# A change to a kernel

A Trainium2 kernel in raw Bass. Each change is traced through the code before it is run; then its result is given, and at the end why.

## The inputs

From the reference program:

~~~python
D_MODEL = 1024
BATCH = 1
SEQ = 512
DEPTH = 2
HG_HEADS = 4
HG_DIM = 128
HG_WIDTH = HG_HEADS * HG_DIM
HG_CHUNK = 64
NSA_HEADS = 8
NSA_KV_HEADS = 2
NSA_GROUP = NSA_HEADS // NSA_KV_HEADS
NSA_DIM = 64
NSA_WIDTH = NSA_HEADS * NSA_DIM
NSA_KV_WIDTH = NSA_KV_HEADS * NSA_DIM
CMP_LEN = 32
CMP_STRIDE = 16
CMP_HIDDEN = 256
SLC_LEN = 64
SLC_TOP = 16
SLC_QBLOCK = 32
WINDOW = 512
SWA_QBLOCK = 128
N_BRANCH = 3
MIX_WIDTH = HG_WIDTH + NSA_WIDTH
D_FF = ((8 * D_MODEL + 3 * 256 - 1) // (3 * 256)) * 256
ROPE_THETA = 10000.0
RMS_EPS = 1e-6
NEG = -1e30
FORCED_SCORE = 1e9
IN_SPLITS = (HG_WIDTH, HG_WIDTH, HG_WIDTH, HG_WIDTH, NSA_WIDTH,
             NSA_KV_WIDTH, NSA_KV_WIDTH, NSA_KV_WIDTH, NSA_KV_WIDTH, NSA_KV_WIDTH, NSA_KV_WIDTH,
             NSA_HEADS * N_BRANCH)
IN_WIDTH = sum(IN_SPLITS)
IN_SPLIT_POINTS = tuple(int(v) for v in np.cumsum(IN_SPLITS)[:-1])
DEPTH_2 = 1
HEAD_DIM = 64
FOX_HEADS = 8
FOX_WIDTH = FOX_HEADS * HEAD_DIM
DIFF_HEADS = 4
def setup_inputs(seed=0):
    out = dict(first_inputs(seed))
    for name, value in second_inputs(seed + 1).items():
        if name != "x":
            out[name + "_2"] = value
    return out
def setup_inputs(seed=0):
    import zlib
    import numpy as np
    out = dict(_drawn_inputs(seed))
    spreads = {}
    factors = {'hg_lb_logits': 5.621,
     'q_gain': 4.261,
     'k_gain': 4.115,
     'cmp_pe_k': 3.168,
     'g_mix_2': 3.455,
     'b_fgate_2': 4.58,
     'lambda_q2_2': 3.255,
     'lambda_k2_2': 8.0,
     'g_diff_sub_2': 7.875,
     'g_cross_2': 8.0,
     'g_mem_2': 8.0,
     'g_ffn_2': 2.915,
     'b_group_2': 8.0,
     'b_expert_2': 8.0,
     'g_final_2': 2.757}
    for name, (base, spread) in spreads.items():
        noise = np.random.default_rng([zlib.crc32(name.encode()), seed]).standard_normal(out[name].shape)
        drawn = base * np.exp(spread * noise) if base else spread * noise
        out[name] = __import__('jax').numpy.asarray(drawn.astype(out[name].dtype))
    for name, factor in factors.items():
        out[name] = (out[name] * factor).astype(out[name].dtype)
    return out
~~~

## The kernel

This version passes the check below. Parts that the changes do not touch are left out, as marked.

~~~python
from contextlib import ExitStack
import numpy as np
import concourse.bass as bass
from concourse import mybir
F32 = mybir.dt.float32
F32R = mybir.dt.float32r
BF16 = mybir.dt.bfloat16
I32 = mybir.dt.int32
ALU = mybir.AluOpType
ACT = mybir.ActivationFunctionType
AX = mybir.AxisListType
P = 128
T = 512
D = 1024
KO = D // P
QT = T // P
DEPTH = 2
HEADS = 8
CMP_N = (T - 32) // 16 + 1
FF = 2816
FFC = FF // P
RING = 4
MEM = 256
NEXP = 32
# ... lines 25 to 32 left out
T_WO = 34
T_FFI = 42
T_FFO = 86
T_LAYER = 108
# ... lines 37 to 39 left out
C_MIX, C_FFN, C_GN, C_QG, C_KG, C_PE, C_LB, NCOL = 0, 8, 16, 17, 18, 21, 85, 93
ARENA = 20480
# ... lines 42 to 50 left out
TWO_PI = 2 * np.pi
ROPES = 7
# ... lines 53 to 59 stand in the diff
    evac=20,
    f=4, ln=4, kd=4, kqexp=4, ediff=4, eexp=4, e=4, gram=16, at=16, qk=4,
    vh=4, vn=2,
    stat=ROPES, rrstd=ROPES, qn=ROPES, rot=ROPES, rope=ROPES,
    gatem=1, gate=1, gatet=1, gates=1,
    kz=1, dbuild=2, hid=2, kc=1, kce=1, vc=1, vcc=1,
# ... lines 66 to 73 stand in the diff
          w_gate, w_up, w_down, hm_dram, y_dram, out):
    ctx = ExitStack()
    with ctx:
        def sb(name, shape, dt=F32):
            return ctx.enter_context(nc.sbuf_tensor(name, shape, dt))
        PS = ctx.enter_context(nc.psum_tensor("PS", [P, 8, 512], F32))
        xT = sb("xT", [P, KO, T])
        def aliased(dt, *shapes):
            with ExitStack() as scope:
                return [scope.enter_context(nc.sbuf_tensor(name, shape, dt)) for name, shape in shapes]
        xh, xl = aliased(F32R, ("xh", [P, KO, T]), ("xl", [P, KO, T]))
        xraw = sb("xraw", [P, 2 * KO * T])
        xn = xraw[:, 0:KO * T].rearrange("p (a b) -> p a b", b=T)
        xr = xraw[:, KO * T:].rearrange("p (a b) -> p a b", b=T)
# ... lines 88 to 93 left out
        lcol = sb("lcol", [P, NCOL])
# ... lines 95 to 99 left out
        eps = sb("eps", [P, 4])
        grp = eps[:, 2:4]
        sq2 = sb("sq2", [P, 2, T])
        lnb = sb("lnb", [P, T])
        cos, sin = tabs[:, 0:T], tabs[:, T:2 * T]
        ones_d, ones_h, ones_64, rotm, ident = (mats[:, i * P:i * P + P] for i in range(5))
        valid0 = mats[:, 5 * P:5 * P + 1]
# ... lines 107 to 109 left out
        arena = sb("arena", [P, ARENA])
        def at_(off, *shape):
            n = int(np.prod(shape))
            assert off + n <= ARENA, (off, n)
            v = arena[:, off:off + n]
            if len(shape) == 2:
                v = v.rearrange("p (a b) -> p a b", b=shape[1])
            elif len(shape) == 3:
                v = v.rearrange("p (a b c) -> p a b c", b=shape[1], c=shape[2])
            elif len(shape) == 4:
                v = v.rearrange("p (a b c d) -> p a b c d", b=shape[1], c=shape[2], d=shape[3])
            return v
        kT = at_(3584, 4, T)
        qT = at_(5632, 4, T)
        mixT = at_(3584, 8, T)
# ... lines 125 to 131 left out
        VC = at_(19968, 2, 4, 64)
        E = at_(0, LEVELS, T)
        craw = at_(18944, 2, T)
# ... lines 135 to 140 stand in the diff
        memn = at_(12288, KO, MEM)
        merged = sga[:, 0:8, :]
        LOADED = dict(G=8192, U=12288, D=16384)
# ... lines 144 to 148 left out
        def low(w, k):
            return arena_r[:, LOADED[w] + 1024 * k:LOADED[w] + 1024 * k + 1024]
# ... lines 151 to 158 left out
        ftmp = sb("ftmp", [P, 2, T])
# ... lines 160 to 164 left out
        gtmp = sb("gtmp", [P, 8 * P])
        xs, = aliased(F32R, ("xs", [P, 2, 2, T]))
# ... lines 167 to 169 left out
        rstd = rrs[:, 0, :]
# ... lines 171 to 173 left out
        DB = ekb[:, :, :].rearrange("p (v a) (g s) -> p v a g s", a=2, g=2)
# ... lines 175 to 177 left out
        Lt = sb("Lt", [P, 2, 24])
        Rc = sb("Rc", [P, 24])
        gates = sb("gates", [P, QT, 24])
        oa = qg
        mixtok = ftmp[:, 0, :]
# ... lines 183 to 185 left out
        sems = {k: ctx.enter_context(nc.semaphore(k)) for k in EV}
# ... lines 187 to 191 left out
        a_ch = ctx.enter_context(nc.semaphore("a_ch"))
        v_ch = ctx.enter_context(nc.semaphore("v_ch"))
# ... lines 194 to 224 left out
        MS = {k: ctx.enter_context(nc.semaphore("m_" + k)) for k in (
            "go", "gx", "gy", "lgT", "lgs", "tr", "te", "hd", "lg", "rq", "rp", "A", "rk", "ro", "oh",
            "tb", "ti", "xt", "xea", "xev", "sl", "hm", "ht", "he", "hl", "yea", "yev", "gf", "fa", "fs", "ff",
            "useG", "useU", "useD", "highG", "highU", "highD", "lowG", "lowU", "lowD")}
        MS.update({k: [ctx.enter_context(nc.semaphore(f"m_{k}{u}")) for u in range(n)]
                   for k, n in (("xg", 2), ("wG", 2), ("wU", 2), ("wD", 2), ("yd", 2), ("yg", QT))})
        def lin(i, u, mult=1, c=0):
# ... lines 232 to 246 left out
        def nth(name, l, n):
            return l * EV[name] + (n + CREDIT.get(name, 0))
        def nsa_items():
# ... lines 250 to 263 stand in the diff
                        n = P * (qt + 1)
                        sc = [(0, n, qr[:, h % 4, q], kz[:, br, g, 0:n]), (n - P, n, ident_b, causal_b)]
# ... lines 266 to 279 stand in the diff
            sc = [(0, n, q, kk)] + list(extra) + [(n - P, n, ident_b, causal_b)]
            return dict(kind=kind, n=n, sc=sc, nb=qt + 1, pv=pv, L=L)
        def block2_items():
            items = []
            for qt in range(QT):
                qs, n = slice(qt * P, qt * P + P), P * (qt + 1)
                this = []
                for h in range(8):
                    half = slice(64 * (h % 2), 64 * (h % 2) + 64)
                    pv = [(PS[:, 5, 64 * h:64 * h + 64], kb, fv[:, kb, 64 * h:64 * h + 64], kb == 0, kb == qt)
# ... lines 290 to 292 left out
                for i in range(4):
                    for c in range(2):
                        half = slice(64 * c, 64 * c + 64)
                        pv = [(PS[:, 6 + c, P * i:P * i + P], kb, dv[:, kb, P * i:P * i + P], kb == 0, kb == qt)
# ... lines 297 to 309 left out
        def cross_items(k0, t0):
            items = []
            for qt in range(QT):
                this = []
# ... lines 314 to 326 left out
        def number(items, k0=0, t0=0):
# ... lines 328 to 346 left out
        NSA = nsa_items()
        BL2 = block2_items()
        CROSS = cross_items(64, 72)
        LAG_T, LAG_V = 3, 4
        block = ctx.enter_context(nc.Block())
        @block.sync
        def _(sp):
# ... lines 354 to 366 left out
            sp.dma_start(par[:, 0:M_END], par_in).then_inc(sems["b_in"], 16)
            sp.dma_start(gtmp[:, 0:T].bitcast(I32), pos_in).then_inc(sems["b_in"], 16)
            sp.dma_start(memn[:, :, :], memT_in).then_inc(sems["b_in"], 16)
            load_tiles(PARAMS2_AT, NTILES)
            sp.wait_ge(sems["xs"], nth("xs", DEPTH, 8))
# ... lines 372 to 381 stand in the diff
                    if prev != "first":
                        load("D", i, u - 1, expert(-1))
# ... lines 384 to 427 left out
                                        ).then_inc(sems["split"], 1)
            def unsplit(base, t):
                pool.wait_ge(slot[t % RING], base * (16 // RING) + 16 * (t // RING + 1))
                pool.wait_ge(sems["split"], base + t)
                pool.sem_inc(sems["whi"], 1)
                pool.sem_inc(sems["split"], 1)
# ... lines 434 to 503 left out
        def _(act_e):
            def ln_exp_tables():
                if tables["set"] != "ln exp":
                    act_e.preload_act_table_set("natural_log_exp_and_others")
                tables["set"] = "ln exp"
            tables = {"set": None}
            def norm_rstd(l, n, hn, m, src=xT, w=T, bank=0):
                ln_exp_tables()
                for c in range(KO):
# ... lines 513 to 516 left out
                        act_e.wait_ge(sems["sqsum"], nth("sqsum", l, i - 1))
                    nc.scalar.activation(sq2[:, c % 2, 0:w], src[:, c, :], ACT.Square).then_inc(sems["sq"], 1)
                act_e.wait_ge(sems["sqsum"], nth("sqsum", l, 8 * n + 8))
                nc.scalar.activation(lnb[:, 0:w], PS[:, bank, 0:w], ACT.Ln, bias=eps[:, 0:1]).then_inc(a_ch, 1)
                act_e.wait_ge(a_ch, a_step())
                nc.scalar.activation(rstd[:, 0:w], lnb[:, 0:w], ACT.Exp, scale=-0.5).then_inc(sems["rstd"], 1)
                if m is not None:
# ... lines 524 to 529 stand in the diff
                return ch["base"] + ch["n"]
            def head_squares(l, h):
                if h >= 2:
                    act_e.wait_ge(sems["hst"], nth("hst", l, h - 1))
                nc.scalar.activation(sq2[:, h % 2, :], mixT[:, h, :], ACT.Square).then_inc(sems["hsq"], 1)
# ... lines 535 to 540 left out
            def evac(l, t):
# ... lines 542 to 552 left out
                    ins = rope_evac(l, t - 12, src, T)
                else:
# ... lines 555 to 561 stand in the diff
                elif kind == "feat":
                    evac(l, i)
# ... lines 564 to 609 left out
                                         ACT.Identity).then_inc(sems["gates"], 1)
                elif kind == "kz":
                    act_e.wait_ge(sems["rope"], nth("rope", l, 6))
                    act_e.wait_ge(sems["tile"], nth("tile", l, T_V + 2))
                    for br in range(2):
                        for g in range(2):
                            ins = nc.scalar.activation(kz[:, br, g, :], kr[:, br, :], ACT.Identity,
                                                       scale=grp[:, g:g + 1])
# ... lines 618 to 635 left out
                elif kind == "hn":
# ... lines 637 to 647 left out
                    nc.scalar.activation(lnb[:, :], PS[:, 2 + i % 2, :], ACT.Ln, bias=eps[:, 0:1]).then_inc(a_ch, 1)
                    act_e.wait_ge(a_ch, a_step())
                    nc.scalar.activation(rrs[:, i % 2, :], lnb[:, :], ACT.Exp, scale=-0.5).then_inc(sems["hrs"], 1)
                elif kind == "attention":
                    attend(l, NSA)
# ... lines 653 to 661 stand in the diff
            def step2(kind, i):
                l = DEPTH
                if kind == "norm":
# ... lines 665 to 733 left out
                        act_e.wait_ge(sems["tr"], nth("tr", l, it["t3"] + 1))
                        if it["sum3"]:
                            act_e.wait_ge(sems["pt"], nth("pt", l, it["t3"] + 1))
# ... lines 737 to 824 left out
            for qt in range(QT):
# ... lines 826 to 829 left out
                nc.scalar.activation(small[:, 4 + qt:5 + qt], small[:, qt:qt + 1], ACT.Ln, scale=1.0 / D,
                                           bias=eps[:, 0:1]).then_inc(a_ch, 1)
# ... lines 832 to 835 left out
        def _(v):
            ch = {"base": 0, "n": 0}
            def v_step():
                ch["n"] += 1
                return ch["base"] + ch["n"]
            def low_parts(l, m):
                for c in range(KO):
# ... lines 843 to 859 stand in the diff
                    low_parts(l, i)
                elif kind == "gate_h":
                    v.wait_ge(sems["evac"], nth("evac", l, i + 1))
                    nc.vector.tensor_scalar(ftmp[:, i % 2, :], kT[:, i, :], lcol[:, C_LB + 4 + i:C_LB + 5 + i],
                                                  lcol[:, C_LB + i:C_LB + i + 1], ALU.mult, ALU.add).then_inc(v_ch, 1)
# ... lines 865 to 932 left out
                elif kind == "dbuild":
                    v.wait_ge(sems["evac"], nth("evac", l, 19 + i))
                    for part in range(2):
                        for g in range(2):
                            for hf in range(2):
# ... lines 938 to 940 left out
                                dst = DB[64 * hf:64 * hf + 64, i, part, g, :].rearrange("p (s j) -> p s j", j=8)
# ... lines 942 to 969 left out
                elif kind == "hn":
                    v.wait_ge(sems["hrs"], nth("hrs", l, i + 1))
                    nc.vector.scalar_tensor_tensor(out=mixT[:, i, :], in0=mixT[:, i, :],
                                                         scalar=lcol[:, C_GN:C_GN + 1], in1=rrs[:, i % 2, :],
                                                         op0=ALU.mult, op1=ALU.mult).then_inc(v_ch, 1)
                    v.wait_ge(v_ch, v_step())
# ... lines 976 to 995 stand in the diff
                            v.wait_ge(sems["tile"], l * T_LAYER + j * 2 + (T_FFO + u - 1 + RING))
                            nc.vector.tensor_copy(xs[:, u, 0, :], act[:, j * 2 + u, :]).then_inc(sems["xsh"], 1)
                            v.wait_ge(sems["xsh"], l * FFC + j * 2 + (u + 1))
                            nc.vector.tensor_tensor(xs[:, u, 1, :], act[:, j * 2 + u, :], xs[:, u, 0, :], ALU.subtract
                                                    ).then_inc(sems["xs"], 1)
                    residual(l, 1, T_FFO + FFC)
            def step2(kind, i):
                l = DEPTH
                if kind == "norm":
                    n = NORMS2[i][0]
                    v.wait_ge(sems["rstd"], nth("rstd", l, n + 1))
                    for c in range(KO):
                        g = (M_MIX, M_MEM, M_CROSS, M_FFN)[i] + c
                        buf, src, w = (xr, xT, T) if i in (0, 2) else (memn, memn, MEM) if i == 1 else (xn, xT, T)
                        nc.vector.scalar_tensor_tensor(out=buf[:, c, :], in0=src[:, c, :], scalar=par[:, g:g + 1],
                                                       in1=rstd[:, 0:w], op0=ALU.mult, op1=ALU.mult
                                                       ).then_inc(sems["xr" if i in (0, 2) else "xn"], 1)
# ... lines 1013 to 1101 left out
                        v.wait_ge(sems["pt"], nth("pt", l, 72 + 20))
# ... lines 1103 to 1105 left out
            def by_head(x, d):
                return x.rearrange("p (h d) -> p h d", d=d)
# ... lines 1108 to 1116 left out
                nc.vector.sem_inc(sems["mixtok"], 1)
# ... lines 1118 to 1121 left out
                ins.then_inc(sems["ofree"], 1)
                v.wait_ge(sems["ofree"], nth("ofree", l, qt + 1))
# ... lines 1124 to 1132 left out
                                        ).then_inc(sems["mixtok"], 1)
                v.wait_ge(sems["mixtok"], nth("mixtok", l, 2 * qt + 2))
            def cross_combine(l, qt):
                nc.vector.reciprocal(Rc[:, 0:4], Lt[:, qt % 2, 0:4]).then_inc(v_ch, 1)
                v.wait_ge(v_ch, v_step())
                nc.vector.tensor_tensor(by_head(ftmp[:, 0, 0:256], 64), by_head(PS[:, 5, 0:256], 64),
                                              Rc[:, 0:4].unsqueeze(2).broadcast_to([P, 4, 64]), ALU.mult
                                              ).then_inc(v_ch, 1)
# ... lines 1141 to 1181 stand in the diff
                    if it and it["kind"] != "mix":
                        k = it["k"]
                        v.wait_ge(sems["sc"], nth("sc", l, k + 1))
# ... lines 1185 to 1188 left out
                                v.wait_ge(sems["tr"], nth("tr", l, it["t3"] + 1))
# ... lines 1190 to 1202 left out
                        v.wait_ge(sems["tr"], nth("tr", l, t + 1))
                        if "pv2" in it:
                            v.wait_ge(sems["pv"], nth("pv", l, it["pv2"] + 1))
# ... lines 1206 to 1219 left out
                                ins = nc.vector.tensor_copy(it["dst"], src)
                        else:
                            if it["kind"] == "cmp":
                                nc.vector.tensor_reduce(it["L"], Pr[it["k"] % 3][:, 0:P].rearrange(
                                    "p (h n) -> p h n", n=32), AX.X, ALU.add)
                            ins = nc.vector.tensor_copy(PTs[t % 2][:, 0:n], PS[:, 3 + t % 2, 0:n])
                        ins.then_inc(sems["pt"], 1)
                    it = items[s - LAG_V] if 0 <= s - LAG_V < len(items) else None
                    if it and "last" in it:
                        v.wait_ge(sems["pv"], nth("pv", l, it["k"] + 1))
                        if it["t"] >= 0:
                            v.wait_ge(sems["pt"], nth("pt", l, it["t"] + 1))
# ... lines 1232 to 1501 left out
        def _(pe):
            mm = nc.tensor.matmul
            def mm3(out, a, b, start, stop):
                mm(out, a[0], b[0], start=start, stop=False)
                mm(out, a[0], b[1], start=False, stop=False)
                return mm(out, a[1], b[0], start=False, stop=stop)
            def weights(t, cols):
                return whi[:, t % 2, cols], wlo[:, t % RING, cols]
            def feature_major(l, out, t, wait, wait_low=None):
                if wait is None:
                    for c in range(KO):
                        ins = mm3(out, weights(t, slice(c * P, c * P + P)), (xh[:, c, :], xl[:, c, :]),
                                  start=(c == 0), stop=(c == 7))
                    return ins
                for c in range(KO):
                    pe.wait_ge(sems["xh"], nth("xh", l, wait + c + 1))
                    for w in weights(t, slice(c * P, c * P + P)):
                        mm(out, w, xh[:, c, :], start=(c == 0 and w.name == whi.name), stop=False)
                for c in range(KO):
                    pe.wait_ge(sems["xn"], nth("xn", l, (wait if wait_low is None else wait_low) + c + 1))
# ... lines 1522 to 1528 stand in the diff
                    t = tile_of(i)
                    pe.wait_ge(sems["split"], nth("split", l, t + 1))
                    pe.wait_ge(sems["evac"], nth("evac", l, i - 1))
                    feature_major(l, PS[:, i % 2, :], t, 0 if i == 0 else None).then_inc(sems["tile"], 1)
# ... lines 1533 to 1535 left out
                    pe.wait_ge(sems["split"], nth("split", l, T_HI + i + 1))
# ... lines 1537 to 1545 left out
                    pe.wait_ge(sems["split"], nth("split", l, T_V + i + 1))
# ... lines 1547 to 1599 left out
                        pe.wait_ge(sems["gates"], nth("gates", l, 1))
# ... lines 1601 to 1604 left out
                            pe.wait_ge(sems["split"], nth("split", l, t + 1))
# ... lines 1606 to 1667 left out
                elif kind == "attention":
# ... lines 1669 to 1674 left out
                    pe.wait_ge(sems["rope"], nth("rope", l, 7))
                    attend(l, NSA)
# ... lines 1677 to 1694 stand in the diff
                        for u in range(4):
                            t = T_FFO + 1 + u
                            pe.wait_ge(sems["split"], l * T_LAYER + j * 4 + (t + 1))
                            pe.wait_ge(sems["xs"], l * EV["xs"] + j * 4 + (8 + 2 + u))
                            kouter(l, None, t, 9 + u, False, False)
                    kouter(l, T_FFO + FFC - 1, T_FFO + FFC - 1, 8 + FFC - 1, False, (l + 1, 0))
            def step2(kind, i):
# ... lines 1702 to 1710 left out
                    pe.wait_ge(sems["split"], nth("split", l, t + 1))
# ... lines 1712 to 1714 left out
                            pe.wait_ge(sems["xn"], nth("xn", l, 8 + c + 1))
# ... lines 1716 to 1731 left out
                        pe.wait_ge(sems["xn"], nth("xn", l, 16))
# ... lines 1733 to 1735 left out
                        pe.wait_ge(sems["split"], nth("split", l, t0 + q + 1))
# ... lines 1737 to 1763 left out
                    pe.wait_ge(sems["pt"], nth("pt", l, 72))
                    pe.wait_ge(sems["p"], nth("p", l, 64))
                    for c in range(8):
                        pe.wait_ge(sems["split"], nth("split", l, B_AB + c + 1))
# ... lines 1768 to 1774 left out
                elif kind == "kouter":
                    if i == 0:
                        pe.wait_ge(sems["ofree"], nth("ofree", l, 4))
                        for k in range(8):
                            kouter(l, B_WO + k, B_WO + k, k, k == 0, k == 7 and (l, 2))
                    else:
                        pe.wait_ge(sems["p"], nth("p", l, 80))
                        pe.wait_ge(sems["pt"], nth("pt", l, 72 + 20))
                        pe.wait_ge(sems["ofree"], nth("ofree", l, 8))
                        for k in range(2):
                            kouter(l, B_CO + k, B_CO + k, 8 + k, k == 0, k == 1 and (l, 3))
            def square_sum(l, n, c, bank=0, w=T):
# ... lines 1787 to 1806 stand in the diff
                    if it and it["kind"] != "mix":
                        k = it["k"]
# ... lines 1809 to 1811 left out
                            pe.wait_ge(sems["pt"], nth("pt", l, 72))
# ... lines 1813 to 1815 left out
                        ins.then_inc(sems["sc"], 1)
                    it = items[s - LAG_T] if 0 <= s - LAG_T < len(items) else None
                    if it:
                        t = it["t"]
# ... lines 1820 to 1835 stand in the diff
                        if it.get("first", 0):
                            pe.wait_ge(sems["ofree"], nth("ofree", l, it["first"]))
                        for o, b, rhs, start, stop in it["pv"]:
                            ins = mm(o, PTs[it["t"] % 2][:, b * P:b * P + P], rhs, start=start, stop=stop)
                        ins.then_inc(sems["pv"], 1)
# ... lines 1841 to 1852 left out
                pe.wait_ge(sems["xn"], nth("xn", DEPTH, 24 + c + 1))
# ... lines 1854 to 1962 left out
STEPS2 = (
# ... lines 1964 to 1969 left out
    + [("attention", 0), ("merge", 0), ("kouter", 0), ("norm", 2), ("feat", 34), ("feat", 35), ("cross", 0),
       ("kouter", 1), ("norm", 3)])
EARLY = 5
# ... lines 1973 to 1979 stand in the diff
    out = np.zeros((NTILES, P, 1024), np.float32)
    for l in range(DEPTH):
# ... lines 1982 to 2052 left out
        for j, br in enumerate((1, 2, 0)):
# ... lines 2054 to 2059 left out
def misc_weights(a):
    out = np.zeros((P, DEPTH, MISC), np.float32)
    for l in range(DEPTH):
        out[:, l, 0:192] = lhs_tile(a["w_in"][l][:, 3328:3352]).reshape(P, 192)
# ... lines 2064 to 2069 stand in the diff
    ang = np.arange(T, dtype=np.float32)[None, :] * freqs[np.arange(P) % half][:, None]
    p = np.arange(P)
# ... lines 2072 to 2090 left out
    for qt in range(QT):
# ... lines 2092 to 2101 left out
def kernel(**inputs):
# ... lines 2103 to 2107 left out
    arrays = {
# ... lines 2109 to 2114 left out
        "par_in": block2_params(a),
        "sel_in": np.ascontiguousarray(np.broadcast_to((np.arange(P)[:, None, None] == np.arange(8)[None, :, None]),
# ... lines 2117 to 2123 stand in the diff
           for k, x in arrays.items()}
    hm_dram = nc.dram_tensor("hm_dram", (T, D), F32, kind="Internal").ap()
# ... lines 2126 to 2130 left out
~~~

## The check

Each version is built for the chip and then run in the instruction-level simulator with its race detector on. The run must end, and the outputs must be finite and agree with the reference within bounds. A version can fail by a data race, a semaphore race, a deadlock, NaN or inf, wrong values, a read of memory that it has not written, or a refusal by the build. The simulator fills memory that was never written with NaN and refuses most reads of bytes that still belong to an earlier tile. The race detector takes semaphore waits and drains, with what follows from them, as order. Queue order serves between TensorE's matmuls and transposes, except in the row-tile case below; on another engine it does not order a compute instruction's write after an earlier compute instruction's read, whatever the distance. It also counts as data races, when nothing orders them, two engines on one PSUM bank and 32-partition quadrant, reads included; two matmuls from different row tiles of one tiling mode into one bank and quadrant; and two Pool instructions in which different Q7 cores both read or both write the same 16 partitions, the cores being counted from each operand's start partition. A wait on an engine's compute instruction covers its earlier compute instructions. Most reads of SBUF or PSUM bytes last written under another tensor's name are refused, padding included.

## Change 1, to the kernel above

~~~diff
--- before.py
+++ after.py
@@ -53,7 +53,7 @@
 EV = dict(
     tile=T_LAYER,
     whi=T_LAYER, split=T_LAYER,
-    sq=16, sqsum=16, rstd=2, xr=16, xh=16, xn=16,
+    sq=16, sqsum=9, rstd=2, xr=8, xh=16, xn=16,
     xs=30, xsh=FFC,
     res=14, h=16,
     params=2,
@@ -66,8 +66,8 @@
     ket=3, kec=3, osum=4, oc=4, ds=3, s=3,
     hsq=4, hst=4, hrs=4, hn=4,
     sc=72, mx=72, p=72, tr=76, pt=76, pv=72,
-    ofree=4, mixtok=4,
-    silu=FFC, act=FFC,
+    ofree=12, mixtok=4,
+    silu=FFC, act=FFC, scaled=FFC, sqadd=1,
     b_in=0, sel=0, trig=0, trigs=0, fl=0, fls=0, nck=0, lam=0, lams=0, fv=0, dv=0, cv=0, mrg=0, ms=0, msr=0)
 CREDIT = dict(tile=RING, evac=2, rrstd=1, rope=1, h=8, act=2)
 def build(nc, ring_w, xT_in, cols_in, misc_in, tabs_in, masks_in, par_in, sel_in, pos_in, memT_in, gfin_in,
@@ -135,6 +135,7 @@
         keT = at_(7680, 3, 4, P)
         Sst = at_(7680 + 1536, 4, P)
         act = at_(0, FFC, T)
+        sq8 = at_(7168, KO, T)
         fq, fk, fv = at_(0, 4, T), at_(2048, 4, T), at_(4096, 4, T)
         dq, dk, dv = at_(6144, 4, T), at_(8192, 4, T), at_(10240, 4, T)
         sga = at_(12288, 16, T)
@@ -250,14 +251,14 @@
             items = []
             for qt in range(QT):
                 q = slice(qt * P, qt * P + P)
-                this = []
+                cmp, full = [], ([], [])
                 for g in range(2):
                     half = slice(64 * g, 64 * g + 64)
                     sc = [(0, P, ident_b, maskb[:, 2 * P + qt * P:3 * P + qt * P])]
                     for j in range(4):
                         sc.append((32 * j, 32 * j + CMP_N, qr[half, j, q], kcr[half, 0:CMP_N]))
                     pv = [(PS[:, 7, 256 * g:256 * g + 256], 0, VC[:, g].rearrange("p j d -> p (j d)"), True, True)]
-                    this.append(dict(kind="cmp", n=P, sc=sc, nb=1, pv=pv, L=Lt[:, qt % 2, 4 * g:4 * g + 4]))
+                    cmp.append(dict(kind="cmp", n=P, sc=sc, nb=1, pv=pv, L=Lt[:, qt % 2, 4 * g:4 * g + 4]))
                 for br in range(2):
                     for h in range(HEADS):
                         g = h // 4
@@ -266,14 +267,17 @@
                         pv = [(PS[:, 5 + br, 64 * h:64 * h + 64], kb,
                                Vn[:, kb, 128 * br + 64 * g:128 * br + 64 * g + 64], kb == 0, kb == qt)
                               for kb in range(qt + 1)]
-                        this.append(dict(kind="full", n=n, sc=sc, nb=qt + 1, pv=pv,
-                                         L=Lt[:, qt % 2, 8 + 8 * br + h:9 + 8 * br + h]))
-                this[0]["first"] = qt
-                this[-1]["last"] = qt
+                        full[br].append(dict(kind="full", n=n, sc=sc, nb=qt + 1, pv=pv,
+                                             L=Lt[:, qt % 2, 8 + 8 * br + h:9 + 8 * br + h]))
+                for j, part in enumerate((full[0], cmp, full[1])):
+                    part[0]["first"] = max(3 * (qt - 1) + j + 1, 0) if qt else 0
+                    part[-1]["last"] = qt, j
+                this = full[0] + cmp + full[1]
                 mix = dict(kind="mix", mixn=qt, nb=4, src=mixtok,
                            dst=mixT[:, 4:8, (qt - 1) * P:qt * P])
                 items += this[:7] + ([mix] if qt else []) + this[7:]
-            items += [None, dict(kind="mix", mixn=QT, nb=4, src=mixtok, dst=mixT[:, 4:8, (QT - 1) * P:QT * P])]
+            items += [None, dict(kind="mix", mixn=QT, nb=4, src=mixtok, late=True,
+                                 dst=mixT[:, 4:8, (QT - 1) * P:QT * P])]
             return number(items)
         def causal_item(kind, qt, q, kk, pv, L, extra=()):
             n = P * (qt + 1)
@@ -372,10 +376,9 @@
             def load(w, i, u, e):
                 for h in range(2):
                     sp.wait_ge(MS["use" + w], lin(i, u, 2, h - 1))
-                    src = {"G": w_gate, "U": w_up, "D": w_down}[w][e].rearrange("(k p) n -> p k n", p=P)
-                    n, lo = src.shape[1] // 2, LOADED[w] + 2048 * h
-                    sp.dma_start(arena[:, lo:lo + 2048].rearrange("p (k n) -> p k n", k=n), src[:, n * h:n * h + n, :]
-                                 ).then_inc(MS["w" + w][h], 16)
+                    src = {"G": w_gate, "U": w_up, "D": w_down}[w][e]
+                    lo = LOADED[w] + 2048 * h
+                    sp.dma_start(arena[:, lo:lo + 2048], src[:, 2048 * h:2048 * h + 2048]).then_inc(MS["w" + w][h], 16)
             def feed(i, u, expert, prev, next_):
                 if prev:
                     load("U", i, u, expert(0))
@@ -524,6 +527,17 @@
                     for c in range(KO):
                         act_e.wait_ge(sems["xr"], nth("xr", l, 8 * m + c + 1))
                         nc.scalar.activation(xh[:, c, :], xr[:, c, :], ACT.Identity).then_inc(sems["xh"], 1)
+            def late_norm(l):
+                ln_exp_tables()
+                for c in range(KO):
+                    act_e.wait_ge(sems["h"], nth("h", l, c + 1))
+                    nc.scalar.activation(xh[:, c, :], xT[:, c, :], ACT.Identity, scale=lcol[:, C_FFN + c:C_FFN + c + 1]
+                                         ).then_inc(sems["xh"], 1)
+                    nc.scalar.activation(sq8[:, c, :], xT[:, c, :], ACT.Square).then_inc(sems["sq"], 1)
+                act_e.wait_ge(sems["sqsum"], nth("sqsum", l, 9))
+                nc.scalar.activation(lnb[:, :], PS[:, 4, :], ACT.Ln, bias=eps[:, 0:1]).then_inc(a_ch, 1)
+                act_e.wait_ge(a_ch, a_step())
+                nc.scalar.activation(rstd[:, :], lnb[:, :], ACT.Exp, scale=-0.5).then_inc(sems["rstd"], 1)
             ch = {"base": 0, "n": 0}
             def a_step():
                 ch["n"] += 1
@@ -555,7 +569,9 @@
                     ins = nc.scalar.activation(craw[:, t - 18, :], src, ACT.Identity)
                 ins.then_inc(sems["evac"], 1)
             def step(l, kind, i):
-                if kind == "norm":
+                if kind == "norm" and i == 1:
+                    late_norm(l)
+                elif kind == "norm":
                     norm_rstd(l, i, i, i)
                     if i == 0:
                         act_e.wait_ge(sems["params"], nth("params", l, 2))
@@ -653,9 +669,9 @@
                 elif kind == "ffn":
                     def body(j):
                         for u in range(2):
-                            act_e.wait_ge(sems["tile"], l * T_LAYER + j * 4 + (T_FFI + 2 * u + 1 + RING))
+                            act_e.wait_ge(sems["scaled"], l * FFC + j * 2 + (u + 1))
                             act_e.wait_ge(sems["act"], l * FFC + j * 2 + (u + 1))
-                            nc.scalar.activation(sq2[:, u, :], PS[:, 2 * u, :], ACT.Silu).then_inc(sems["silu"], 1)
+                            nc.scalar.activation(sq2[:, u, :], ftmp[:, u, :], ACT.Silu).then_inc(sems["silu"], 1)
                     tables["set"] = None
                     with act_e.Fori(0, FFC // 2) as j:
                         body(j)
@@ -843,17 +859,26 @@
                     v.wait_ge(sems["xh"], nth("xh", l, 8 * m + c + 1))
                     nc.vector.tensor_tensor(xl[:, c, :], xr[:, c, :], xh[:, c, :], ALU.subtract
                                             ).then_inc(sems["xn"], 1)
-            def stream(l, k, tile, value):
+            def stream(l, k, tile, value, buf=None):
+                buf = k % 2 if buf is None else buf
                 v.wait_ge(sems["tile"], tile)
-                nc.vector.tensor_copy(xs[:, k % 2, 0, :], value).then_inc(v_ch, 1)
+                nc.vector.tensor_copy(xs[:, buf, 0, :], value).then_inc(v_ch, 1)
                 v.wait_ge(v_ch, v_step())
-                nc.vector.tensor_tensor(xs[:, k % 2, 1, :], value, xs[:, k % 2, 0, :], ALU.subtract
+                nc.vector.tensor_tensor(xs[:, buf, 1, :], value, xs[:, buf, 0, :], ALU.subtract
                                         ).then_inc(sems["xs"], 1)
             def step(l, kind, i):
-                if kind == "norm":
+                if kind == "norm" and i == 1:
+                    v.wait_ge(sems["sq"], nth("sq", l, 16))
+                    for c in range(1, KO):
+                        ins = nc.vector.tensor_tensor(sq8[:, 0, :], sq8[:, 0, :], sq8[:, c, :], ALU.add)
+                        if c < KO - 1:
+                            ins.then_inc(v_ch, 1)
+                            v.wait_ge(v_ch, v_step())
+                    ins.then_inc(sems["sqadd"], 1)
+                elif kind == "norm":
                     v.wait_ge(sems["rstd"], nth("rstd", l, i + 1))
                     for c in range(KO):
-                        g = (C_MIX if i == 0 else C_FFN) + c
+                        g = C_MIX + c
                         nc.vector.scalar_tensor_tensor(out=xr[:, c, :], in0=xT[:, c, :], scalar=lcol[:, g:g + 1],
                                                        in1=rstd[:, :], op0=ALU.mult, op1=ALU.mult
                                                        ).then_inc(sems["xr"], 1)
@@ -976,20 +1001,26 @@
                     nc.vector.tensor_tensor(mixT[:, i, :], mixT[:, i, :], sgT[:, i, :], ALU.mult
                                             ).then_inc(sems["hn"], 1)
                 elif kind == "attention":
+                    stream(l, 0, nth("tile", l, T_WO - 1), mixT[:, 0, :], 1)
                     attend(l, NSA, nsa_combine)
                 elif kind == "wout":
                     v.wait_ge(sems["pt"], nth("pt", l, EV["pt"]))
                     v.wait_ge(sems["mixtok"], nth("mixtok", l, 4))
-                    for k in range(8):
-                        stream(l, k, nth("tile", l, T_WO + k - 1), mixT[:, k, :])
-                    residual(l, 0, T_WO + 8)
+                    for k in range(1, 8):
+                        stream(l, k, nth("tile", l, T_WO + k - 1), mixT[:, k, :], (k + 1) % 2)
+                    residual(l, 0, T_WO + 8, (8, lcol[:, C_FFN:C_FFN + KO]))
                 elif kind == "ffn":
                     with v.Fori(0, FFC // 2) as j:
+                        v.wait_ge(sems["rstd"], nth("rstd", l, 2))
                         for u in range(2):
+                            v.wait_ge(sems["tile"], l * T_LAYER + j * 4 + (T_FFI + 2 * u + 1 + RING))
+                            nc.vector.tensor_tensor(ftmp[:, u, :], PS[:, 2 * u, :], rstd, ALU.mult
+                                                    ).then_inc(sems["scaled"], 1)
+                            v.wait_ge(sems["tile"], l * T_LAYER + j * 4 + (T_FFI + 2 * u + 2 + RING))
+                            nc.vector.tensor_tensor(gtmp[:, T * u:T * u + T], PS[:, 2 * u + 1, :], rstd, ALU.mult)
                             v.wait_ge(sems["silu"], l * FFC + j * 2 + (u + 1))
-                            v.wait_ge(sems["tile"], l * T_LAYER + j * 4 + (T_FFI + 2 * u + 2 + RING))
-                            nc.vector.tensor_tensor(act[:, j * 2 + u, :], sq2[:, u, :], PS[:, 2 * u + 1, :], ALU.mult
-                                                    ).then_inc(sems["act"], 1)
+                            nc.vector.tensor_tensor(act[:, j * 2 + u, :], sq2[:, u, :], gtmp[:, T * u:T * u + T],
+                                                    ALU.mult).then_inc(sems["act"], 1)
                     with v.Fori(0, FFC // 2) as j:
                         v.wait_ge(sems["act"], nth("act", l, FFC))
                         for u in range(2):
@@ -1141,41 +1172,46 @@
                 v.wait_ge(v_ch, v_step())
                 nc.vector.sem_inc(sems["mixtok"], 1)
                 nc.vector.sem_inc(sems["ofree"], 1)
-            def residual(l, n, last_tile):
+            def residual(l, n, last_tile, late=None):
+                def low(c):
+                    v.wait_ge(sems["xh"], nth("xh", l, late[0] + c + 1))
+                    nc.vector.scalar_tensor_tensor(out=xl[:, c, :], in0=xT[:, c, :], scalar=late[1][:, c:c + 1],
+                                                   in1=xh[:, c, :], op0=ALU.mult, op1=ALU.subtract
+                                                   ).then_inc(sems["xn"], 1)
                 for c in range(KO):
                     if c < 7:
                         v.wait_ge(sems["res"], nth("res", l, 7 * n + c + 1))
                     else:
                         v.wait_ge(sems["tile"], nth("tile", l, last_tile))
                     nc.vector.tensor_tensor(xT[:, c, :], xT[:, c, :], PS[:, c, :], ALU.add).then_inc(sems["h"], 1)
-            def nsa_combine(l, qt):
-                if qt:
-                    v.wait_ge(sems["mixtok"], nth("mixtok", l, qt))
-                nc.vector.reciprocal(Rc[:, :], Lt[:, qt % 2, :]).then_inc(v_ch, 1)
+                    if late and c >= 2:
+                        low(c - 2)
+                if late:
+                    low(6)
+                    low(7)
+            def nsa_combine(l, last):
+                qt, part = last
+                b, bank = ((1, 5), (0, 7), (2, 6))[part]
+                h = slice(8 * b, 8 * b + 8)
+                nc.vector.reciprocal(Rc[:, h], Lt[:, qt % 2, h]).then_inc(v_ch, 1)
                 v.wait_ge(v_ch, v_step())
-                nc.vector.tensor_tensor(Rc[:, :].rearrange("p (b h) -> p b h", b=3),
-                                              Rc[:, :].rearrange("p (b h) -> p b h", b=3),
-                                              gates[:, qt, :].rearrange("p (h b) -> p b h", b=3), ALU.mult
-                                              ).then_inc(v_ch, 1)
+                nc.vector.tensor_tensor(Rc[:, h], Rc[:, h], gates[:, qt, :].rearrange("p (h b) -> p b h", b=3)[:, b, :],
+                                        ALU.mult).then_inc(v_ch, 1)
                 v.wait_ge(v_ch, v_step())
-                if qt == 0:
-                    nc.vector.tensor_scalar(Rc[:, 0:8], Rc[:, 0:8], valid0, None, ALU.mult).then_inc(v_ch, 1)
+                if part == 1 and qt == 0:
+                    nc.vector.tensor_scalar(Rc[:, h], Rc[:, h], valid0, None, ALU.mult).then_inc(v_ch, 1)
                     v.wait_ge(v_ch, v_step())
-                def r(b):
-                    return Rc[:, 8 * b:8 * b + 8].unsqueeze(2).broadcast_to([P, 8, 64])
-                def o(bank):
-                    return PS[:, bank, :].rearrange("p (h d) -> p h d", d=64)
-                def w(x):
-                    return x.rearrange("p (h d) -> p h d", d=64)
-                nc.vector.tensor_tensor(w(oa[:, 0, :]), o(5), r(1), ALU.mult)
-                nc.vector.tensor_tensor(w(oa[:, 1, :]), o(6), r(2), ALU.mult).then_inc(v_ch, 1)
-                v.wait_ge(v_ch, v_step())
-                nc.vector.tensor_tensor(oa[:, 0, :], oa[:, 0, :], oa[:, 1, :], ALU.add).then_inc(v_ch, 1)
-                v.wait_ge(v_ch, v_step())
-                ins = nc.vector.tensor_tensor(w(oa[:, 1, :]), o(7), r(0), ALU.mult)
-                ins.then_inc(sems["ofree"], 1)
-                v.wait_ge(sems["ofree"], l * 4 + (qt + 1))
-                nc.vector.tensor_tensor(mixtok, oa[:, 0, :], oa[:, 1, :], ALU.add).then_inc(sems["mixtok"], 1)
+                nc.vector.tensor_tensor(by_head(oa[:, min(part, 1), :], 64), by_head(PS[:, bank, :], 64),
+                                        Rc[:, h].unsqueeze(2).broadcast_to([P, 8, 64]), ALU.mult
+                                        ).then_inc(sems["ofree"], 1)
+                v.wait_ge(sems["ofree"], l * 12 + (3 * qt + part + 1))
+                if part == 1:
+                    nc.vector.tensor_tensor(oa[:, 0, :], oa[:, 0, :], oa[:, 1, :], ALU.add).then_inc(v_ch, 1)
+                    v.wait_ge(v_ch, v_step())
+                if part == 2:
+                    if qt:
+                        v.wait_ge(sems["mixtok"], nth("mixtok", l, qt))
+                    nc.vector.tensor_tensor(mixtok, oa[:, 0, :], oa[:, 1, :], ALU.add).then_inc(sems["mixtok"], 1)
             def attend(l, items, combine):
                 for s in range(len(items) + LAG_V):
                     it = items[s] if s < len(items) else None
@@ -1522,7 +1558,7 @@
                     ins = mm(out, whi[:, t % 2, c * P:c * P + P], xl[:, c, :], start=False, stop=(c == 7))
                 return ins
             def step(l, kind, i):
-                if kind == "norm":
+                if kind == "norm" and i == 0:
                     for c in range(EARLY, KO):
                         square_sum(l, i, c)
                 elif kind == "feat":
@@ -1677,18 +1713,29 @@
                 elif kind == "wout":
                     pe.wait_ge(sems["hn"], nth("hn", l, 4))
                     pe.wait_ge(sems["p"], nth("p", l, EV["p"]))
+                    pe.wait_ge(sems["pt"], nth("pt", l, EV["pt"] - 1))
+                    kouter(l, T_WO, T_WO, 0, True, False, range(4), 1)
+                    turn_mix(l, NSA[-1])
+                    pe.wait_ge(sems["ofree"], nth("ofree", l, 12))
+                    kouter(l, T_WO, T_WO, 0, True, False, range(5, 8), 1)
                     pe.wait_ge(sems["pt"], nth("pt", l, EV["pt"]))
-                    pe.wait_ge(sems["ofree"], nth("ofree", l, 4))
-                    for k in range(8):
-                        kouter(l, T_WO + k, T_WO + k, k, k == 0, k == 7 and (l, 1))
+                    kouter(l, T_WO, T_WO, 0, True, False, (4,), 1).then_inc(sems["tile"], 1)
+                    for k in range(1, 8):
+                        kouter(l, T_WO + k, T_WO + k, k, False, k == 7, buf=(k + 1) % 2)
                 elif kind == "ffn":
-                    with pe.Fori(0, FFC // 2) as j:
+                    for u in range(4):
+                        pe.wait_ge(sems["split"], nth("split", l, T_FFI + u + 1))
+                        feature_major(l, PS[:, u, :], T_FFI + u, 8 if u == 0 else None).then_inc(sems["tile"], 1)
+                        if u == 1:
+                            pe.wait_ge(sems["sqadd"], nth("sqadd", l, 1))
+                            mm(PS[:, 4, :], ones_d, sq8[:, 0, :], start=True, stop=True).then_inc(sems["sqsum"], 1)
+                    with pe.Fori(1, FFC // 2) as j:
                         for u in range(4):
                             t = T_FFI + u
                             pe.wait_ge(sems["split"], l * T_LAYER + j * 4 + (t + 1))
                             if u % 2 == 0:
                                 pe.wait_ge(sems["act"], l * FFC + j * 2 + (u // 2 + 1))
-                            feature_major(l, PS[:, u, :], t, 8 if u == 0 else None).then_inc(sems["tile"], 1)
+                            feature_major(l, PS[:, u, :], t, None).then_inc(sems["tile"], 1)
                     pe.wait_ge(sems["act"], nth("act", l, FFC))
                     kouter(l, T_FFO, T_FFO, 8, True, False)
                     with pe.Fori(0, 5) as j:
@@ -1787,20 +1834,29 @@
                 pe.wait_ge(sems["sq"], nth("sq", l, 8 * n + c + 1))
                 mm(PS[:, bank, 0:w], ones_d, sq2[:, c % 2, 0:w], start=(c == 0), stop=(c == 7)
                    ).then_inc(sems["sqsum"], 1)
-            def kouter(l, wait_t, t, k, first, last):
+            def kouter(l, wait_t, t, k, first, last, chunks=range(8), buf=None):
                 if wait_t is not None:
                     pe.wait_ge(sems["split"], nth("split", l, wait_t + 1))
                     pe.wait_ge(sems["xs"], nth("xs", l, k + 1))
-                for c in range(8):
-                    ins = mm3(PS[:, c, :], weights(t, slice(c * P, c * P + P)),
-                              (xs[:, k % 2, 0, :], xs[:, k % 2, 1, :]),
+                buf = k % 2 if buf is None else buf
+                for c in chunks:
+                    ins = mm3(PS[:, c, :], weights(t, slice(c * P, c * P + P)), (xs[:, buf, 0, :], xs[:, buf, 1, :]),
                               start=first, stop=bool(last))
+                    if len(chunks) < 8:
+                        continue
                     if c == 7:
                         ins.then_inc(sems["tile"], 1)
                     elif last:
                         ins.then_inc(sems["res"], 1)
-                    if last and c >= KO - EARLY:
+                    if isinstance(last, tuple) and c >= KO - EARLY:
                         square_sum(*last, c - (KO - EARLY))
+                return ins
+            def turn_mix(l, it):
+                t = it["t"]
+                pe.wait_ge(sems["mixtok"], nth("mixtok", l, it["mixn"]))
+                for b in range(it["nb"]):
+                    ins = nc.tensor.transpose(PS[:, 3 + t % 2, b * P:b * P + P], it["src"][:, b * P:b * P + P], ident)
+                ins.then_inc(sems["tr"], 1)
             def attend(l, items):
                 for s in range(len(items) + LAG_V):
                     it = items[s] if s < len(items) else None
@@ -1820,16 +1876,14 @@
                         if t >= 2:
                             pe.wait_ge(sems["pt"], nth("pt", l, t - 1))
                         if it["kind"] == "mix":
-                            pe.wait_ge(sems["mixtok"], nth("mixtok", l, it["mixn"]))
-                            for b in range(it["nb"]):
-                                ins = nc.tensor.transpose(PS[:, 3 + t % 2, b * P:b * P + P],
-                                                          it["src"][:, b * P:b * P + P], ident)
+                            if "late" not in it:
+                                turn_mix(l, it)
                         else:
                             pe.wait_ge(sems["p"], nth("p", l, it["k"] + 1))
                             for b in range(it["nb"]):
                                 ins = nc.tensor.transpose(PS[:, 3 + t % 2, b * P:b * P + P],
                                                           Pr[it["k"] % 3][:, b * P:b * P + P], ident)
-                        ins.then_inc(sems["tr"], 1)
+                            ins.then_inc(sems["tr"], 1)
                     it = items[s - LAG_V] if 0 <= s - LAG_V < len(items) else None
                     if it and it["kind"] != "mix":
                         pe.wait_ge(sems["pt"], nth("pt", l, it["t"] + 1))
@@ -1973,7 +2027,7 @@
 PARAMS2_AT = 204
 DECAYED_AT = [7, 9, 13, 13, 17, 17, 20, 20]
 A_CH = 2 + ROPES + 4
-V_CH = 61 + 2 + 8
+V_CH = 61 + 2 + 8 + 12 + 6
 def lhs_tile(w):
     return w.reshape(KO, P, -1).transpose(1, 0, 2)
 def ring_tiles(a):
@@ -2064,6 +2118,9 @@
         out[:, l, 192:320] = a["cmp_w2_k"][l].reshape(2, P, 64).transpose(1, 0, 2).reshape(P, P)
         out[:, l, 320:448] = a["cmp_w2_v"][l].reshape(2, P, 64).transpose(1, 0, 2).reshape(P, P)
     return out
+def expert_rows(w):
+    n = w.shape[1] // P
+    return np.ascontiguousarray(w.reshape(NEXP, n, P, -1).transpose(0, 2, 1, 3)).reshape(NEXP, P, 4096)
 def constants():
     half = 32
     freqs = (np.float32(10000.0) ** (-np.arange(half, dtype=np.float32) / np.float32(half))).astype(np.float32)
@@ -2117,7 +2174,8 @@
                                                        (P, 8, P))).astype(np.float32),
         "pos_in": np.ascontiguousarray(np.broadcast_to(a["positions_2"], (P, T))).astype(np.int32),
         "gfin_in": np.ascontiguousarray(np.broadcast_to(a["g_final_2"], (P, D))),
-        "w_gate": a["w_exp_gate_2"][0], "w_up": a["w_exp_up_2"][0], "w_down": a["w_exp_down_2"][0],
+        "w_gate": expert_rows(a["w_exp_gate_2"][0]), "w_up": expert_rows(a["w_exp_up_2"][0]),
+        "w_down": expert_rows(a["w_exp_down_2"][0]),
         "memT_in": np.ascontiguousarray(a["mem_2"][0].T.reshape(KO, P, MEM).transpose(1, 0, 2)),
     }
     aps = {k: nc.dram_tensor(k, x.shape, mybir.dt.from_np(x.dtype), kind="ExternalInput").ap()
~~~

### Trace

1. The diff in order.
 - `EV`: `sqsum` 16→9, `xr` 16→8, `ofree` 4→12; new `scaled=FFC` and `sqadd=1`.
 - New arena view `sq8` at 7168, 8×512 words.
 - `nsa_items` reorders each query tile into full[0], cmp, full[1], with per-part `first`/`last` and a `late` mix.
 - Expert loads become flat; `expert_rows` rearranges on the host.
 - ScalarE gets `late_norm`; the Silu input moves from PSUM to `ftmp`.
 - `stream` gains a buffer argument; the VectorE norm 1 becomes a tree into `sq8[:,0]`.
 - Stream 0 moves ahead of attention; `residual` also writes `xl`.
 - The ffn multiplies by `rstd` into `ftmp` and `gtmp`.
 - `nsa_combine` is split in three.
 - TensorE gets a split kouter 0, `turn_mix`, and a peeled first ffn trip with a sum into bank 4.
 - `V_CH` grows by 12+6.

2. Does `V_CH` match? The old combine used 4 steps per tile plus 1 for qt 0, 17 in all. The new one uses 2 steps in each of 12 parts (24), 4 for the part-1 adds and 1 for valid0, 29 in all, so +12. Norm 1 adds for c=1..7, with 6 increments (c<7). `A_CH` keeps one step for the norm. The counts agree.

3. `ofree` and the output banks. `first` for qt=1 is 1, 2, 3 for banks 5, 7, 6; for qt=3 it is 7, 8, 9. The combine increments to `l*12 + 3*qt+part+1`, so the bank for part j of tile qt-1 is freed at 3(qt-1)+j+1. wout waits for 12 before banks 5 to 7. These match.

4. `oa` reuse. Part 0 of tile qt+1 writes `oa[:,0]`, which the mixtok add of tile qt read. Is that write-after-read open, now that the old mixtok wait has moved? The reciprocal issued after the add increments `v_ch` and is waited for, and a wait covers earlier instructions of the engine. Part 2's write of `oa[:,1]` follows the `v_ch` wait after the part-1 add. Closed.

5. The late mix. The last item has t=75, bank 3+1=4. TensorE waits for pt EV-1=75, so items 0..74 are evacuated, and p=72; banks 0..3 are then free for `range(4)`. `turn_mix` needs mixtok 4, which the VectorE combine of the last part gives before its own wait on tr 76. Bank 4 is written by kouter only after pt 76. kouter 0 waits for xs 1, which the stream before attention gives. No cycle appears.

6. xs buffers. k=0 uses buffer 1, k=1 buffer 0, k=7 buffer 0. Stream k=2 rewrites buffer 1 after the tile count T_WO+1, that is after kouter 0. The ffn's k=8 uses buffer 0 after the tiles of wout have completed. Consistent on both engines.

7. Norm 1 memory. `sq8` chunk 0 occupies 7168..7679, the same words as `mixT[:,7]` (3584+7·512). ScalarE writes it after h 1, which VectorE gives after stream 7 read mixT[7]; that wait covers the reads. `act` chunks 14..21 overlap `sq8`, but the act loop starts with a wait on `rstd` 2, after sqsum 9, after the matmul's read. Bank 4 is written after sqadd, which needs all sq and so all h. Banks 0..3: bank 0 waits for xh, hence h 1; later banks follow the xn waits. Closed.

8. `low(c)` reads `xT[:,c]`, which VectorE wrote itself. Its wait on xh 8+c+1 follows ScalarE's wait on h c+1, so the write has landed. Closed.

9. `ftmp` in the ffn. VectorE writes `ftmp[:,u]` and increments scaled; ScalarE waits for `l*FFC + j*2+u+1`: 1, 2 at j=0, 11, 12 at j=5, 21, 22 at j=10 for l=0. The next overwrite needs a tile that TensorE issues after act of the previous trip, and act follows silu. Closed.

10. `gtmp` in the ffn. For j=0, u=0 the order on VectorE is:
 - `tensor_tensor(ftmp...)`, incrementing scaled to 1;
 - wait on the up tile;
 - `tensor_tensor(gtmp[:, T*u:T*u+T], PS[:, 2*u+1, :], rstd, ALU.mult)`, with no `then_inc`;
 - `v.wait_ge(sems["silu"], ... + (u+1))`;
 - `tensor_tensor(act..., sq2[:, u, :], gtmp[:, T*u:T*u+T], ALU.mult)`.

 Does the silu wait order the gtmp write before its read? Silu u waits for scaled u+1, and that increment belongs to the instruction before the gtmp write. It also waits for act, which with its credit of 2 is two products back. Nothing in silu's chain comes from the gtmp write. On later trips Silu u can be reached while the up tile is still being computed, so silu may already be satisfied when gtmp is issued.

11. Can something else close it? The tile wait stands in front of the gtmp write, not after it. No VectorE instruction lies between write and read; a wait is handled by the sequencer. VectorE page of the Trainium skill: the pipeline flush does not make a same-engine read-after-write safe, and the next operation's read of what the previous one just wrote comes back partly stale without a semaphore. The same pair recurs at j=5 and j=10, for u=0 and 1, in both layers: unordered 512-word write and read of `gtmp`.

12. Remaining places. The reuse of `gtmp` across trips goes through act, TensorE and tile, so it is ordered. `pos_in` loads into `gtmp` just before tiles from 204 on; layer 1's output tiles start at 108+86=194, past the act loop, though the lines fixing the DMA's place are left out. VectorE reads only one PSUM operand in each new product. `expert_rows` gives rows of 4096 in (k, n) order, the old layout. `sqsum` 9 is 8 for norm 0 and 1 for norm 1.

13. Weighing: counts, banks and waits elsewhere close. The one open pair is the VectorE write of `gtmp` and the VectorE read directly behind it, present on every trip whatever the timing. The forecast is a data race on `gtmp`.

Verdict before the run: it fails with a data race (chance of passing: 10 in 100).

### Result

The version failed with a data race.

~~~text
RaceCondition: Single-core race (core 0)
READ(gtmp) without proper synchronization with prior op WRITE(gtmp) which is DVE instruction #478, but this READ is only synchronized with DVE instructions through #477.
Prior Instruction I-5313 : DVE TensorTensor wait:S[tile]>=R[DVE_tmp_5310] out=[dt.float32@gtmp_set:[[1024, 128], [1, 512]]] in=[dt.float32@PS_set+512:[[4096, 128], [1, 512]], dt.float32@rrs_set:[[1024, 128], [1, 512]]] op=AluOpType.mult 
Current Instruction I-5323 : DVE TensorTensor out=[dt.float32@arena_set:R[DVE_tmp_5328][[20480, 128], [1, 512]]] in=[dt.float32@sq2_set:[[1024, 128], [1, 512]], dt.float32@gtmp_set:[[1024, 128], [1, 512]]] op=AluOpType.mult  update:S[act]++1
~~~

## Trying a fix

Steps 10 and 11 found it: #478 (I-5313) is the `gtmp` write, I-5323 the product. The order stops at #477, the `ftmp` write carrying `scaled`. Moving that increment onto #478 makes the existing `silu` wait cover both, with no extra step inside the `Fori`.

~~~diff
--- before.py
+++ after.py
@@ -1015,8 +1015,8 @@
                         for u in range(2):
                             v.wait_ge(sems["tile"], l * T_LAYER + j * 4 + (T_FFI + 2 * u + 1 + RING))
-                            nc.vector.tensor_tensor(ftmp[:, u, :], PS[:, 2 * u, :], rstd, ALU.mult
+                            nc.vector.tensor_tensor(ftmp[:, u, :], PS[:, 2 * u, :], rstd, ALU.mult)
+                            v.wait_ge(sems["tile"], l * T_LAYER + j * 4 + (T_FFI + 2 * u + 2 + RING))
+                            nc.vector.tensor_tensor(gtmp[:, T * u:T * u + T], PS[:, 2 * u + 1, :], rstd, ALU.mult
                                                     ).then_inc(sems["scaled"], 1)
-                            v.wait_ge(sems["tile"], l * T_LAYER + j * 4 + (T_FFI + 2 * u + 2 + RING))
-                            nc.vector.tensor_tensor(gtmp[:, T * u:T * u + T], PS[:, 2 * u + 1, :], rstd, ALU.mult)
                             v.wait_ge(sems["silu"], l * FFC + j * 2 + (u + 1))
                             nc.vector.tensor_tensor(act[:, j * 2 + u, :], sq2[:, u, :], gtmp[:, T * u:T * u + T],
~~~

The Silu waits for `scaled` from the `gtmp` write, which also covers the earlier `ftmp` write, and the product waits for `silu`; both reads are ordered. `scaled` still rises `FFC` times per layer and `V_CH` is unchanged. The up tile needs no product of its own trip, so no cycle arises. The remaining risk is a fault later in the run, in the second layer or block 2, that this race hid. Chance of passing: 88 in 100.

The patched version passed the check.

The run confirms that the moved increment orders both buffers, with no count changed and no fault behind the race; the patched version was not run on a chip. It cures the fault. It gives up an overlap: a Silu can no longer start while VectorE waits for the up tile or multiplies it. Another way to mend it is a wait of VectorE on the `gtmp` write's own increment, which leaves ScalarE free.

## Why change 1 failed

The deciding rule is in the race detector's message and in the VectorE page of the Trainium skill: program order on VectorE does not make a read after a write safe without a semaphore. The page measures a stale tail on trn2 for consecutive operations. Silu could finish before the `gtmp` write did, so its wait might add no delay, and the product on a chip could be wrong (not run). Before the change the product read the up tile straight from PSUM, behind its `tile` wait, so no such pair existed.

The trace in hindsight. The forecast of a data race was right, and steps 10 and 11 decided it. One description in step 1 is wrong: norm 1 on VectorE is a serial chain of seven adds into `sq8[:, 0, :]`, not a tree; step 2 counts its six increments rightly. Recounted: the combine goes from 17 to 29 steps, plus 6 for the norm; `mixT` chunk 7 starts at 7168; by the code `scaled` rises by 22 per layer, in the failing and in the patched version. Step 12's remark on `pos_in` rested partly on left-out lines. The pass of the patched version, which leaves the lines of the other closures alone except for the source of `scaled` in step 9, agrees with them.

To carry over. When a product that was read straight from PSUM is first staged in an SBUF buffer on VectorE, check that an explicit drain of VectorE stands between the staging write and the consumer, or that the wait before the consumer descends from the staging write itself or from a later VectorE compute instruction, not only from an earlier one.
